# A change to a kernel

A Trainium2 kernel in Tile for eight cores. Each change is traced through the code before it is run; then its result is given, and at the end why.

## The inputs

From the reference program:

~~~python
D_MODEL = 1024
BATCH = 1
SEQ = 256
DEPTH = 2
N_A_LAYERS = DEPTH // 2
N_B_LAYERS = DEPTH - N_A_LAYERS
A_CHUNK = 128
A_GROUPS = 8
A_WIDTH = 2 * D_MODEL
A_GROUP_DIM = A_WIDTH // A_GROUPS
B_HEADS = 16
B_HEAD_DIM = D_MODEL // B_HEADS
B_BLOCK = 256
B_TOPK = 3
B_QCHUNK = 32
N_EXPERTS = 64
TOP_K = 8
N_GROUPS = 8
TOPK_GROUPS = 4
EXPERT_DIM = 256
SHARED_DIM = 256
ROUTED_SCALE = 2.5
MOE_ROW_BLOCK = 128
RMS_EPS = 1e-6
LN_EPS = 1e-5
NEG_INF = -1e30
kernel_name = 'hybrid_gmlp_moba_moe_yoco'
_drawn_inputs = setup_float32
def setup_float32(seed: int = 0) -> dict:
    key = jax.random.key(0)
    ks = jax.random.split(key, 32)
    f32 = jnp.float32
    def nrm(k, shape, s):
        return jax.random.normal(k, shape, f32) * s
    D = D_MODEL
    return {
        'x': nrm(ks[0], (BATCH, SEQ, D), 1.0),
        'c': nrm(ks[1], (BATCH, D), 1.0),
        'ada_w': nrm(ks[2], (DEPTH, D, 6 * D), 0.2 * D ** -0.5),
        'ada_b': nrm(ks[3], (DEPTH, 6 * D), 0.02),
        'norm_mix': 1.0 + nrm(ks[4], (DEPTH, D), 0.02),
        'norm_ffn': 1.0 + nrm(ks[5], (DEPTH, D), 0.02),
        'a_w_in': nrm(ks[6], (N_A_LAYERS, D, 2 * A_WIDTH), D ** -0.5),
        'a_b_in': nrm(ks[7], (N_A_LAYERS, 2 * A_WIDTH), 0.02),
        'a_ln_g': 1.0 + nrm(ks[8], (N_A_LAYERS, A_WIDTH), 0.02),
        'a_ln_b': nrm(ks[9], (N_A_LAYERS, A_WIDTH), 0.02),
        'a_w_s': nrm(ks[10], (N_A_LAYERS, A_GROUPS, A_CHUNK, A_CHUNK), 0.5 * A_CHUNK ** -0.5),
        'a_b_s': 1.0 + nrm(ks[11], (N_A_LAYERS, A_GROUPS, A_CHUNK), 0.02),
        'a_w_out': nrm(ks[12], (N_A_LAYERS, A_WIDTH, D), A_WIDTH ** -0.5),
        'kv_norm': 1.0 + nrm(ks[13], (D,), 0.02),
        'kv_ada_w': nrm(ks[14], (D, 2 * D), 0.2 * D ** -0.5),
        'kv_ada_b': nrm(ks[15], (2 * D,), 0.02),
        'kv_w_k': nrm(ks[16], (D, D), D ** -0.5),
        'kv_w_v': nrm(ks[17], (D, D), D ** -0.5),
        'b_w_q': nrm(ks[18], (N_B_LAYERS, D, D), D ** -0.5),
        'b_w_o': nrm(ks[19], (N_B_LAYERS, D, D), D ** -0.5),
        'moe_router': nrm(ks[20], (DEPTH, D, N_EXPERTS), D ** -0.5),
        'moe_bias': nrm(ks[21], (DEPTH, N_EXPERTS), 0.01),
        'moe_w_gate': nrm(ks[22], (DEPTH, N_EXPERTS, D, EXPERT_DIM), D ** -0.5),
        'moe_w_up': nrm(ks[23], (DEPTH, N_EXPERTS, D, EXPERT_DIM), D ** -0.5),
        'moe_w_down': nrm(ks[24], (DEPTH, N_EXPERTS, EXPERT_DIM, D), EXPERT_DIM ** -0.5),
        'sh_w_gate': nrm(ks[25], (DEPTH, D, SHARED_DIM), D ** -0.5),
        'sh_w_up': nrm(ks[26], (DEPTH, D, SHARED_DIM), D ** -0.5),
        'sh_w_down': nrm(ks[27], (DEPTH, SHARED_DIM, D), SHARED_DIM ** -0.5),
        'final_norm': 1.0 + nrm(ks[28], (D,), 0.02),
    }
def setup_float32(seed=0):
    import zlib
    import numpy as np
    out = dict(_drawn_inputs(seed))
    spreads = {}
    factors = {'norm_mix': 8.0,
     'norm_ffn': 3.374,
     'a_b_in': 8.0,
     'a_ln_g': 8.0,
     'a_ln_b': 8.0,
     'a_b_s': 8.0,
     'kv_norm': 8.0,
     'kv_ada_w': 3.145,
     'kv_ada_b': 8.0,
     'final_norm': 2.739}
    for name, (base, spread) in spreads.items():
        noise = np.random.default_rng([zlib.crc32(name.encode()), seed]).standard_normal(out[name].shape)
        drawn = base * np.exp(spread * noise) if base else spread * noise
        out[name] = __import__('jax').numpy.asarray(drawn.astype(out[name].dtype))
    for name, factor in factors.items():
        out[name] = (out[name] * factor).astype(out[name].dtype)
    return out
def setup_inputs():
    return {k: jnp.asarray(v).astype(jnp.bfloat16) for k, v in setup_float32(0).items()}
~~~

## The kernel

This version passes the check below.

~~~python
from contextlib import ExitStack
from concourse import mybir, bass
BF = mybir.dt.bfloat16
F16 = mybir.dt.float16
F32 = mybir.dt.float32
AF = mybir.ActivationFunctionType
ALU = mybir.AluOpType
AX = mybir.AxisListType
W = ("core_a", "core_b", "hbm")
G = [list(range(8))]
NEXP = 9
def input_shard_spec():
    return {
        "c": (None, W),
        "ada_w": (None, W, None),
        "kv_ada_w": (W, None),
        "a_ln_g": (None, W),
        "a_ln_b": (None, W),
        "a_w_s": (None, W, None, None),
        "a_b_s": (None, W, None),
        "a_w_out": (None, W, None),
        "kv_w_k": (None, W),
        "kv_w_v": (None, W),
        "b_w_q": (None, None, W),
        "b_w_o": (None, W, None),
        "moe_w_gate": (None, W, None, None),
        "moe_w_up": (None, W, None, None),
        "moe_w_down": (None, W, None, None),
        "sh_w_gate": (None, None, W),
        "sh_w_up": (None, None, W),
        "sh_w_down": (None, W, None),
    }
def kernel(tc, ins, outs):
    nc = tc.nc
    es = ExitStack()
    with es:
        cst = es.enter_context(tc.tile_pool(name="cst", bufs=1))
        exp = es.enter_context(tc.tile_pool(name="exp", bufs=NEXP))
        wk = es.enter_context(tc.tile_pool(name="wk", bufs=2))
        ps = es.enter_context(tc.tile_pool(name="ps", bufs=4, space=bass.MemoryType.PSUM))
        pacc = es.enter_context(tc.tile_pool(name="pacc", bufs=1, space=bass.MemoryType.PSUM))
        tiles = {}
        def T(shape, dt, name):
            if name not in tiles:
                tiles[name] = cst.tile(shape, dt, name=name)
            return tiles[name]
        def bank(name):
            return ps.tile([128, 512], F32, name=name, tag="bk")
        def bankh(name, dt=F16):
            return ps.tile([128, 1024], dt, name=name, tag="bk")
        def accs(name):
            return [pacc.tile([128, 512], F32, name=f"{name}{i}", tag=f"acc{i}") for i in range(4)]
        adaA_d = T([128, 8, 16], F32, "adaA_d")
        adaB_d = T([128, 8, 32], F32, "adaB_d")
        adaC_d = T([128, 8, 64], F32, "adaC_d")
        bn_d = T([128, 8, 12], F32, "bn_d")
        wt_d = [T([8, 8, 32], F16, f"wt_d{l}") for l in range(2)]
        XB = T([128, 4, 2048], F16, "XB")
        XD = T([128, 1, 2048], F16, "XD")
        def xv_(t, i):
            return t[:, i, :].rearrange("p (a b) -> p a b", a=8)
        ag_d = [xv_(XB, 0), xv_(XB, 1), xv_(XB, 0)]
        rs_d = [xv_(XB, 2), xv_(XB, 3), xv_(XB, 2), xv_(XD, 0)]
        fin_d = XB[0:32].rearrange("p a b -> p (a b)").bitcast(BF).rearrange("p (r d) -> p r d", r=8)
        shared = [adaA_d, adaB_d, adaC_d, bn_d, *wt_d, XB, XD]
        cc = es.enter_context(tc.collective(replica_groups=G, shared_outs=[t[:] for t in shared], sems=14))
        es.enter_context(tc.manual_schedule())
        semi = iter(cc.sems)
        def xchg(dst, src, **kw):
            s = next(semi)
            inc = cc.remote_dma_broadcast_einops(dst, src, remote_sem=s, **kw)
            cc.wait_inc(s, inc, acquire=[dst])
        def send(dst, src, **kw):
            s = next(semi)
            inc = cc.remote_dma_broadcast_einops(dst, src, remote_sem=s, **kw)
            return lambda: cc.wait_inc(s, inc, acquire=[dst])
        def ag(dst, src):
            xchg(dst, src, repeat="R p f -> S p R f")
        def agk(dst, src):
            xchg(dst.rearrange("p k (r t) -> p k r t", r=8), src, repeat="R p k f -> S p k R f")
        def a2a(dst, src):
            xchg(dst, src, rearrange="R p S f -> S p R f")
        SYNC = mybir.DependencyInfo(mybir.DependencyClass.Sync, mybir.DependencyReason.DATA)
        gates = []
        def gate(inst):
            gates.append(inst)
        def bulk(out, in_):
            i = nc.sync.dma_start(out=out, in_=in_)
            for g in gates:
                tc.add_manual_dep(i.ins, g.ins.name, SYNC, reason="pace")
            gates.clear()
            return i
        def warm(n, w=None):
            if n:
                p = bank(f"p_warm{len(warm_n)}")
                warm_n.append(1)
                for j in range(n):
                    nc.tensor.matmul(out=p[:, 0:128], lhsT=onesb[:], rhs=onesb[:], start=True, stop=True)
        warm_n = []
        early = [exp.tile([128, 6144], BF, name=f"early{i}", tag="ex") for i in range(2)]
        adw = exp.tile([128, 6144], BF, name="adw0", tag="ex")
        adw_src = ins["ada_w"][0]
        crow = T([1, 128], BF, "crow")
        bulk(crow[:], ins["c"][:, :])
        xt = early[0][:, 0:2048].rearrange("p (t d) -> p t d", t=2)
        xsrc = ins["x"][0].rearrange("(t p) d -> p t d", p=128)
        bulk(xt[:, 0, :], xsrc[:, 0, :])
        bulk(xt[:, 1, :], xsrc[:, 1, :])
        bulk(adw[:, 0:2048], adw_src[:, 0:2048])
        vec1 = T([128, 128], BF, "vec1")
        nc.scalar.dma_start(out=vec1[0:96, :], in_=ins["ada_b"].rearrange("l (r c) -> (l r) c", c=128))
        nc.scalar.dma_start(out=vec1[96:112, :], in_=ins["norm_mix"].rearrange("l (r c) -> (l r) c", c=128))
        nc.scalar.dma_start(out=vec1[112:128, :], in_=ins["norm_ffn"].rearrange("l (r c) -> (l r) c", c=128))
        pid_sp = nc.sync.partition_id()
        w_in = ins["a_w_in"][0].rearrange("(k p) n -> p k n", p=128)
        winu = early[1][:, 0:2048].rearrange("p (k n) -> p k n", k=8)
        winv = early[1][:, 2048:4096].rearrange("p (k n) -> p k n", k=8)
        wout = early[1][:, 4096:6144].rearrange("p (k n) -> p k n", k=2)
        bvrow = T([1, 256], BF, "bvrow")
        bulk(winv, w_in[:, :, bass.ds(pid_sp * 256 + 2048, 256)])
        bulk(bvrow[:], ins["a_b_in"][:, bass.ds(pid_sp * 256 + 2048, 256)])
        vec2 = T([38, 128], BF, "vec2")
        wsr = T([128, 128], BF, "wsr")
        bsrow = T([1, 128], BF, "bsrow")
        Lb = T([128, 256], BF, "Lb")
        xo = T([32, 1024], BF, "ob")
        bulk(wsr[:], ins["a_w_s"][0, 0])
        bulk(bsrow[:], ins["a_b_s"][0])
        bulk(Lb[:], ins["a_ln_b"][0:1, :].broadcast_to([128, 256]))
        b_in = ins["a_b_in"][0].rearrange("(r c) -> r c", c=128)
        bulk(vec2[36:38, :], b_in[bass.ds(pid_sp * 2, 2), :])
        bulk(vec2[32:34, :], ins["a_ln_g"][0].rearrange("(r c) -> r c", c=128))
        bulk(vec2[34:36, :], ins["a_ln_b"][0].rearrange("(r c) -> r c", c=128))
        bulk(vec2[0:16, :], ins["kv_ada_b"].rearrange("(r c) -> r c", c=128))
        bulk(vec2[16:24, :], ins["kv_norm"].rearrange("(r c) -> r c", c=128))
        bulk(vec2[24:32, :], ins["final_norm"].rearrange("(r c) -> r c", c=128))
        rt, mbias, shg, shu, shd = [], [], [], [], []
        for l in range(2):
            rt.append(T([128, 8, 64], BF, f"rt{l}"))
            mbias.append(T([32, 64], BF, f"mb{l}"))
            shg.append(T([128, 8, 32], BF, f"shg{l}"))
            shu.append(T([128, 8, 32], BF, f"shu{l}"))
            shd.append(T([32, 1024], BF, f"shd{l}"))
        def load_moe_small(l):
            bulk(rt[l][:], ins["moe_router"][l].rearrange("(k p) n -> p k n", p=128))
            bulk(mbias[l][:], ins["moe_bias"][l : l + 1, :].broadcast_to([32, 64]))
            bulk(shg[l][:], ins["sh_w_gate"][l].rearrange("(k p) n -> p k n", p=128))
            bulk(shu[l][:], ins["sh_w_up"][l].rearrange("(k p) n -> p k n", p=128))
            bulk(shd[l][:], ins["sh_w_down"][l])
        later = {}
        wts = [[], []]
        def stream():
            for l in range(2):
                for e in range(8):
                    t = exp.tile([128, 6144], BF, name=f"ex{l}{e}", tag="ex")
                    g = t[:, 0:2048].rearrange("p (k f) -> p k f", k=8)
                    u = t[:, 2048:4096].rearrange("p (k f) -> p k f", k=8)
                    d = t[:, 4096:6144].rearrange("p (f n) -> p f n", f=2)
                    wts[l].append((g, u, d))
                    yield bulk(g, ins["moe_w_gate"][l, e].rearrange("(k p) f -> p k f", p=128))
                    yield bulk(u, ins["moe_w_up"][l, e].rearrange("(k p) f -> p k f", p=128))
                    yield bulk(d, ins["moe_w_down"][l, e].rearrange("(f p) n -> p f n", p=128))
                if l == 0:
                    adw1 = exp.tile([128, 6144], BF, name="adw1", tag="ex")
                    later["ada"] = adw1
                    yield bulk(adw1[:, 0:2048], ins["ada_w"][1][:, 0:2048])
                    yield bulk(adw1[:, 2048:4096], ins["ada_w"][1][:, 2048:4096])
                    yield bulk(adw1[:, 4096:6144], ins["ada_w"][1][:, 4096:6144])
                    at = exp.tile([128, 6144], BF, name="attw", tag="ex")
                    later["kv"] = at[:, 0:2048]
                    yield bulk(at[:, 0:2048], ins["kv_ada_w"][:, :])
                    for j, (nm, src) in enumerate((("q", ins["b_w_q"][0]), ("k", ins["kv_w_k"]), ("v", ins["kv_w_v"]))):
                        t = at[:, 2048 + j * 1024 : 3072 + j * 1024].rearrange("p (k n) -> p k n", k=8)
                        later[nm] = t
                        yield bulk(t, src.rearrange("(k p) n -> p k n", p=128))
                    later["o"] = at[:, 5120:6144]
                    load_moe_small(1)
                    yield bulk(at[:, 5120:6144], ins["b_w_o"][0])
        st = stream()
        def feed(n):
            for _ in range(n):
                next(st, None)
        ident = T([128, 128], F16, "ident")
        identb = T([128, 128], BF, "identb")
        onesb = T([128, 128], BF, "onesb")
        one_row = T([1, 128], BF, "one_row")
        epsc = T([128, 1], F32, "epsc")
        mhalf = T([128, 2], F32, "mhalf")
        cmask = T([128, 128], BF, "cmask")
        sel = T([8, 8, 128], F16, "sel")
        nc.scalar.preload_act_table(AF.Gelu_apprx_tanh)
        nc.gpsimd.memset(ident[:], 0.0)
        nc.gpsimd.affine_select(out=ident[:], in_=ident[:], compare_op=ALU.not_equal, fill=1.0, base=0, pattern=[[-1, 128]], channel_multiplier=1)
        nc.vector.memset(onesb[:], 1.0)
        nc.vector.memset(one_row[:], 1.0)
        nc.vector.memset(epsc[:], 1e-6)
        nc.vector.memset(mhalf[:], -0.5)
        nc.vector.tensor_copy(out=identb[:], in_=ident[:])
        p = bank("p_c")
        nc.tensor.matmul(out=p[:, 0:1], lhsT=crow[:], rhs=one_row[:, 0:1], start=True, stop=True)
        cth = T([128, 1], F32, "cth")
        ccol = T([128, 1], F32, "ccol")
        csil = T([128, 1], F16, "csil")
        nc.vector.tensor_copy(out=ccol[:], in_=p[:, 0:1])
        nc.scalar.activation(out=cth[:], in_=ccol[:], func=AF.Tanh, scale=0.5)
        nc.vector.tensor_scalar(out=cth[:], in0=cth[:], scalar1=0.5, scalar2=0.5, op0=ALU.mult, op1=ALU.add)
        nc.vector.tensor_mul(out=csil[:], in0=cth[:], in1=ccol[:])
        warm(38)
        po = T([128, 8, 8, 32], F16, "po")
        jv = po[:].rearrange("p a b c -> p (a b c)").bitcast(BF)
        ssx = T([128, 2], F32, "ssx")
        rsx = T([128, 2], F32, "rsx")
        nc.scalar.activation(out=jv[:, 0:1024], in_=xt[:, 0, :], func=AF.Square, accum_out=ssx[:, 0:1])
        nc.vector.scalar_tensor_tensor(out=jv[:, 1024:2048], in0=xt[:, 1, :], scalar=1.0, in1=xt[:, 1, :], op0=ALU.mult, op1=ALU.mult, accum_out=ssx[:, 1:2])
        nc.vector.tensor_scalar(out=rsx[:], in0=ssx[:], scalar1=1.0 / 1024, scalar2=1e-6, op0=ALU.mult, op1=ALU.add)
        nc.gpsimd.tensor_tensor(out=rsx[:], in0=rsx[:], in1=mhalf[:], op=ALU.pow)
        def ada_part(dst_sb, wtile, c0, n, o0=0):
            p = bank(f"p_ada{c0}_{o0}")
            for j in range(n):
                nc.tensor.matmul(out=p[:, j : j + 1], lhsT=wtile[:, (c0 + j) * 128 : (c0 + j + 1) * 128], rhs=csil[:], start=True, stop=True)
            return nc.vector.tensor_copy(out=dst_sb[:, o0 : o0 + n], in_=p[:, 0:n])
        adaA_s = T([128, 16], F32, "adaA_s")
        gate(ada_part(adaA_s, adw, 0, 16))
        ag(adaA_d[:], adaA_s[:])
        bulk(winu, w_in[:, :, bass.ds(pid_sp * 256, 256)])
        bulk(adw[:, 2048:4096], adw_src[:, 2048:4096])
        dg = T([128, 2, 128], F16, "dg")
        for t in range(2):
            nc.vector.tensor_scalar(out=dg[:, t, :], in0=ident[:], scalar1=rsx[:, t : t + 1], scalar2=None, op0=ALU.mult)
        pv1 = bankh("p_v1", BF)
        nc.tensor.transpose(out=pv1[:, 0:128], in_=vec1[:], identity=identb[:])
        vc = T([128, 166], F32, "vc")
        nc.vector.tensor_copy(out=vc[:, 0:128], in_=pv1[:, 0:128])
        V2 = 128
        px = accs("px")
        def pxv(k):
            return px[k // 2][:, (k % 2) * 256 : (k % 2) * 256 + 256]
        KO = [0, 4, 1, 5, 2, 6, 3, 7]
        for k in KO:
            for t in range(2):
                nc.tensor.matmul(out=pxv(k)[:, t * 128 : (t + 1) * 128], lhsT=xt[:, t, k * 128 : (k + 1) * 128], rhs=dg[:, t, :], start=True, stop=True)
        warm(14)
        mod = T([128, 112], F32, "mod")
        def ada_sum(dst, c0, n, parts):
            t = wk.tile([128, 64], F32, name=f"as{c0}", tag="adas")
            nc.vector.tensor_reduce(out=t[:, 0:n], in_=dst[:].rearrange("p r c -> p c r"), axis=AX.X, op=ALU.add)
            for a, b0, m in parts:
                nc.vector.tensor_add(out=mod[:, c0 + a : c0 + a + m], in0=t[:, a : a + m], in1=vc[:, b0 : b0 + m])
        ada_sum(adaA_d, 0, 16, [(0, 0, 16)])
        Amix = T([128, 8], F32, "Amix")
        nc.vector.scalar_tensor_tensor(out=Amix[:], in0=mod[:, 8:16], scalar=1.0, in1=vc[:, 96:104], op0=ALU.add, op1=ALU.mult)
        h0 = early[0][:, 2048:4096].bitcast(F16).rearrange("p (t d) -> p t d", t=8)
        for k in KO:
            if k < 4:
                nc.vector.tensor_scalar(out=h0[:, k, :], in0=pxv(k), scalar1=Amix[:, k : k + 1], scalar2=mod[:, k : k + 1], op0=ALU.mult, op1=ALU.add)
            else:
                nc.scalar.activation(out=h0[:, k, :], in_=pxv(k), func=AF.Identity, scale=Amix[:, k : k + 1], bias=mod[:, k : k + 1])
        wT = T([128, 128], BF, "wT")
        p = bankh("p_ws", BF)
        nc.tensor.transpose(out=p[:, 0:128], in_=wsr[:], identity=identb[:])
        nc.vector.tensor_copy(out=wT[:], in_=p[:, 0:128])
        nc.gpsimd.affine_select(out=wT[:], in_=wT[:], compare_op=ALU.is_ge, fill=0.0, base=0, pattern=[[1, 128]], channel_multiplier=-1)
        ea = wk.tile([128, 2, 8, 128], BF, name="ea", tag="oh", bufs=1)[:].rearrange("p a b c -> p (a b c)")
        eb = wk.tile([128, 8, 256], F16, name="eb", tag="ohT", bufs=1)[:].rearrange("p a b -> p (a b)")
        v = ea[:, 0:1024].bitcast(F32).rearrange("p (a b) -> p a b", a=2)
        bst = T([128, 2, 6], F32, "bst")
        pg = [bank(f"p_gv{t}") for t in range(2)]
        for i, k in enumerate(KO):
            for t in range(2):
                nc.tensor.matmul(out=pg[t][:, 0:256], lhsT=h0[:, k, t * 128 : (t + 1) * 128], rhs=winv[:, k, :], start=(i == 0), stop=False)
        for t in range(2):
            nc.tensor.matmul(out=pg[t][:, 0:256], lhsT=one_row[:], rhs=bvrow[:], start=False, stop=True)
        for t in range(2):
            nc.scalar.activation(out=v[:, t, :], in_=pg[t][:, 0:256], func=AF.Gelu_apprx_tanh)
            gb = nc.vector.bn_stats(out=bst[:, t, :], in_=v[:, t, :])
        ag(bn_d[:], bst[:].rearrange("p a b -> p (a b)"))
        gate(gb)
        bulk(adw[:, 4096:6144], adw_src[:, 4096:6144])
        bulk(wout, ins["a_w_out"][0].rearrange("(d p) n -> p d n", p=128))
        bulk(xo[:], ins["x"][0, bass.ds(pid_sp * 32, 32), :])
        load_moe_small(0)
        nc.tensor.transpose(out=pv1[:, 128:166], in_=vec2[:], identity=identb[0:38, 0:38])
        nc.vector.tensor_copy(out=vc[:, 128:166], in_=pv1[:, 128:166])
        u = ea[:, 1024:1536].bitcast(F16).rearrange("p (a b) -> p a b", a=2)
        for d in range(2):
            p = bank(f"p_gu{d}")
            for k in range(8):
                nc.tensor.matmul(out=p[:, 0:256], lhsT=winu[:, k, d * 128 : (d + 1) * 128], rhs=h0[:, k, :], start=(k == 0), stop=(k == 7))
            nc.scalar.activation(out=u[:, d, :], in_=p[:, 0:256], func=AF.Gelu_apprx_tanh, bias=vc[:, V2 + 36 + d : V2 + 37 + d])
        Cb = eb[:, 0:512].bitcast(F32).rearrange("p (a b) -> p a b", a=2)
        p = bank("p_cb")
        for d in range(2):
            nc.tensor.matmul(out=p[:, d * 128 : (d + 1) * 128], lhsT=Lb[:, d * 128 : (d + 1) * 128], rhs=wT[:], start=True, stop=False)
            nc.tensor.matmul(out=p[:, d * 128 : (d + 1) * 128], lhsT=one_row[:], rhs=bsrow[:], start=False, stop=True)
        nc.scalar.copy(out=Cb.rearrange("p a b -> p (a b)"), in_=p[:, 0:256])
        nc.scalar.preload_act_table_set("natural_log_exp_and_others")
        vn = ea[:, 1536:2048].bitcast(F16).rearrange("p (a b) -> p a b", a=2)
        mv = T([128, 2, 2], F32, "mv")
        rs2 = T([128, 2], F32, "rs2")
        for t in range(2):
            nc.vector.bn_aggr(out=mv[:, t, :], in_=bn_d[:, :, t * 6 : (t + 1) * 6])
        nc.vector.tensor_scalar(out=rs2[:], in0=mv[:, :, 1], scalar1=1e-5, scalar2=None, op0=ALU.add)
        nc.gpsimd.tensor_tensor(out=rs2[:], in0=rs2[:], in1=mhalf[:], op=ALU.pow)
        for t in range(2):
            nc.vector.tensor_scalar(out=vn[:, t, :], in0=v[:, t, :], scalar1=mv[:, t, 0:1], scalar2=rs2[:, t : t + 1], op0=ALU.subtract, op1=ALU.mult)
        psv = [bank(f"p_sv{d}") for d in range(2)]
        warm(10)
        for t in range(2):
            for d in range(2):
                nc.tensor.matmul(out=psv[d][:, t * 128 : (t + 1) * 128], lhsT=vn[:, t, d * 128 : (d + 1) * 128], rhs=wT[:], start=True, stop=True)
        y = eb[:, 512:1024].rearrange("p (a b) -> p a b", a=2)
        for d in range(2):
            tmp = wk.tile([128, 2, 128], F32, name=f"svt{d}", tag="svt")
            nc.vector.scalar_tensor_tensor(
                out=tmp[:], in0=psv[d][:, 0:256].rearrange("p (a b) -> p a b", a=2), scalar=vc[:, V2 + 32 + d : V2 + 33 + d],
                in1=Cb[:, d : d + 1, :].broadcast_to([128, 2, 128]), op0=ALU.mult, op1=ALU.add)
            nc.vector.tensor_mul(out=y[:, d, :], in0=tmp[:].rearrange("p a b -> p (a b)"), in1=u[:, d, :])
        adaB_s = T([128, 32], F32, "adaB_s")
        gB = ada_part(adaB_s, adw, 16, 32)
        ag(adaB_d[:], adaB_s[:])
        gate(gB)
        feed(1)
        def evac_gate(acc, gcol, dst, between=None):
            sm = next(semi)
            inc = 0
            for half in range(2):
                last = {}
                for j in (0, 2, 1, 3):
                    D = half * 4 + j
                    o = po[:, :, D, :]
                    i = acc[D // 2][:, (D % 2) * 256 : (D % 2) * 256 + 256].rearrange("p (s t) -> p s t", s=8)
                    if j < 2:
                        last[0] = nc.vector.tensor_scalar(out=o, in0=i, scalar1=mod[:, gcol + D : gcol + D + 1], scalar2=None, op0=ALU.mult)
                    else:
                        last[1] = nc.scalar.activation(out=o, in_=i, func=AF.Copy, scale=mod[:, gcol + D : gcol + D + 1])
                inc += cc.remote_dma_broadcast_einops(
                    dst[:, :, half * 128 : half * 128 + 128], po[:, :, half * 4 : half * 4 + 4, :].rearrange("p s k t -> p s (k t)"),
                    remote_sem=sm, rearrange="R p S f -> S p R f")
            if between is not None:
                between()
            cc.wait_inc(sm, inc, acquire=[dst])
            gate(last[0])
            gate(last[1])
        xT_cur = [None]
        def exchange(dst, i, wn=13):
            def total():
                p = bank(f"p_rs{i}")
                nc.tensor.matmul(out=p[:, 0:256], lhsT=ident32[:], rhs=xT_cur[0][:].rearrange("p k t -> p (k t)"), start=True, stop=False)
                warm(wn)
                for r in range(8):
                    nc.tensor.matmul(out=p[:, 0:256], lhsT=ident[:], rhs=dst[:, r, :], start=False, stop=(r == 7))
                x2 = T([128, 8, 32], F32, f"xT{i % 2}")
                xT_cur[0] = x2
                xps[0] = p
            return total
        xps = [None]
        ident32 = T([128, 128], F32, "ident32")
        nc.vector.tensor_copy(out=ident32[:], in_=ident[:])
        acc = accs("acc_g")
        for d in range(2):
            for D in range(8):
                nc.tensor.matmul(out=acc[D // 2][:, (D % 2) * 256 : (D % 2) * 256 + 256], lhsT=wout[:, d, D * 128 : (D + 1) * 128], rhs=y[:, d, :], start=(d == 0 and D % 2 == 0), stop=(d == 1), skip_group_check=True)
        xT = T([128, 8, 32], F32, "xT1")
        p = bankh("p_xo", BF)
        for k in range(8):
            nc.tensor.transpose(out=p[:, k * 32 : (k + 1) * 32], in_=xo[:, k * 128 : (k + 1) * 128], identity=identb[0:32, 0:32])
        ada_sum(adaB_d, 16, 32, [(0, 16, 32)])
        Affn = [T([128, 8], F32, f"Affn{l}") for l in range(2)]
        evac_gate(acc, 16, rs_d[0])
        warm(20)
        s0 = exchange(rs_d[0], 0, 3)
        nc.vector.tensor_copy(out=xT[:].rearrange("p k t -> p (k t)"), in_=p[:, 0:256])
        nc.vector.scalar_tensor_tensor(out=Affn[0][:], in0=mod[:, 32:40], scalar=1.0, in1=vc[:, 112:120], op0=ALU.add, op1=ALU.mult)
        xT_cur[0] = xT
        nc.gpsimd.memset(sel[:], 0.0)
        nc.gpsimd.affine_select(out=sel[:], in_=sel[:], compare_op=ALU.not_equal, fill=1.0, base=0, pattern=[[-1, 8], [0, 128]], channel_multiplier=1)
        nc.gpsimd.memset(cmask[:], 0.0)
        nc.gpsimd.affine_select(out=cmask[:], in_=cmask[:], compare_op=ALU.is_ge, fill=-1e30, base=0, pattern=[[-1, 128]], channel_multiplier=1)
        feed(4)
        def bck(col):
            return col.unsqueeze(2).broadcast_to([128, 8, 32])
        def norm_mod(i, A, B):
            x, xp = xT_cur[0], xps[0]
            xpv = xp[:, 0:256].rearrange("p (k t) -> p k t", k=8)
            sq = wk.tile([128, 8, 32], BF, name=f"sq{i}", tag="sq")
            nc.scalar.activation(out=sq[:].rearrange("p k t -> p (k t)"), in_=xp[:, 0:256], func=AF.Square)
            p = bank(f"p_ss{i}")
            warm(5)
            for k in range(8):
                nc.tensor.matmul(out=p[:, 0:32], lhsT=onesb[:], rhs=sq[:, k, :], start=(k == 0), stop=(k == 7))
            rs = wk.tile([128, 32], F32, name=f"rs{i}", tag="rsr")
            src = x
            if A is not None:
                src = wk.tile([128, 8, 32], F32, name=f"nm{i}", tag="nm", bufs=1)
                nc.vector.tensor_mul(out=src[:], in0=xpv, in1=bck(A))
            nc.vector.tensor_copy(out=x[:], in_=xpv)
            nc.scalar.activation(out=rs[:], in_=p[:, 0:32], func=AF.Ln, scale=1.0 / 1024, bias=epsc[:])
            nc.scalar.activation(out=rs[:], in_=rs[:], func=AF.Exp, scale=-0.5)
            warm(12)
            h = T([128, 8, 32], F16, "hn")
            rb = rs[:].unsqueeze(1).broadcast_to([128, 8, 32])
            if B is None:
                gate(nc.vector.tensor_mul(out=h[:], in0=src[:], in1=rb))
                return h, None
            t2 = wk.tile([128, 8, 32], F32, name=f"nm2{i}", tag="nm2", bufs=1)
            nc.vector.tensor_mul(out=t2[:], in0=src[:], in1=rb)
            gate(nc.vector.tensor_add(out=h[:], in0=t2[:], in1=bck(B)))
            h32 = wk.tile([128, 8, 32], F32, name=f"h32{i}", tag="h32", bufs=1)
            hlo = wk.tile([128, 8, 32], F16, name=f"hlo{i}", tag="hlo", bufs=1)
            nc.vector.tensor_add(out=h32[:], in0=t2[:], in1=bck(B))
            nc.vector.tensor_sub(out=hlo[:], in0=h32[:], in1=h[:])
            return h, hlo
        def route(l, h, hlo):
            pr = bank(f"p_rt{l}")
            for i, part in enumerate((h, hlo)):
                for k in range(8):
                    nc.tensor.matmul(out=pr[0:32, 0:64], lhsT=part[:, k, :], rhs=rt[l][:, k, :], start=(i == 0 and k == 0), stop=(i == 1 and k == 7))
            warm(8)
            th = T([32, 64], F32, "th_")
            nc.scalar.activation(out=th[:], in_=pr[0:32, 0:64], func=AF.Tanh, scale=0.5)
            c2 = T([32, 64], F32, "c2_")
            s2 = T([32, 64], F32, "s2_")
            nc.vector.tensor_add(out=c2[:], in0=th[:], in1=b2s[l][:])
            nc.gpsimd.tensor_scalar(out=s2[:], in0=th[:], scalar1=1.0, scalar2=None, op0=ALU.add)
            m1 = T([32, 8], F32, "m1_")
            m2 = T([32, 8], F32, "m2_")
            eq = T([32, 8, 8], F32, "eq_")
            c2g = c2[:].rearrange("p (g e) -> p g e", e=8)
            nc.vector.tensor_reduce(out=m1[:], in_=c2g, axis=AX.X, op=ALU.max)
            nc.vector.tensor_tensor(out=eq[:], in0=c2g, in1=m1[:].unsqueeze(2).broadcast_to([32, 8, 8]), op=ALU.is_equal)
            nc.vector.scalar_tensor_tensor(out=eq[:], in0=eq[:], scalar=-1e30, in1=c2g, op0=ALU.mult, op1=ALU.add)
            nc.vector.tensor_reduce(out=m2[:], in_=eq[:], axis=AX.X, op=ALU.max)
            nc.vector.tensor_add(out=m1[:], in0=m1[:], in1=m2[:])
            Wm = T([32, 64], F32, "Wm_")
            mx = T([32, 2, 8], F32, "mx_")
            pen = T([32, 8], F32, "pen_")
            den = T([32, 1], F32, "den_")
            nc.vector.max(out=mx[:, 0, :], in_=m1[:])
            nc.vector.tensor_scalar(out=pen[:], in0=m1[:], scalar1=mx[:, 0, 3:4], scalar2=1.0, op0=ALU.is_ge, op1=ALU.subtract)
            nc.vector.scalar_tensor_tensor(out=c2g, in0=pen[:].unsqueeze(2).broadcast_to([32, 8, 8]), scalar=1e30, in1=c2g, op0=ALU.mult, op1=ALU.add)
            nc.vector.max(out=mx[:, 1, :], in_=c2[:])
            nc.vector.scalar_tensor_tensor(out=Wm[:], in0=c2[:], scalar=mx[:, 1, 7:8], in1=s2[:], op0=ALU.is_ge, op1=ALU.mult, accum_out=den[:])
            nc.vector.reciprocal(out=den[:], in_=den[:])
            Wl = T([32, 64], F16, "Wl_")
            nc.vector.tensor_scalar(out=Wl[:], in0=Wm[:], scalar1=den[:], scalar2=2.5, op0=ALU.mult, op1=ALU.mult)
            return Wl
        def send_w(l, Wl):
            p = bankh(f"p_wt{l}")
            for S in range(8):
                nc.tensor.transpose(out=p[0:8, S * 32 : (S + 1) * 32], in_=Wl[:, S * 8 : (S + 1) * 8], identity=ident[0:32, 0:32])
            wts_s = T([8, 8, 32], F16, "wts_")
            g = nc.vector.tensor_copy(out=wts_s[:].rearrange("p a b -> p (a b)"), in_=p[0:8, 0:256])
            a2a(wt_d[l][:], wts_s[:])
            gate(g)
            return wt_d[l][:].rearrange("p a b -> p (a b)")
        def prep_moe(l):
            nc.gpsimd.tensor_scalar(out=b2s[l][:], in0=mbias[l][:], scalar1=2.0, scalar2=1.0, op0=ALU.mult, op1=ALU.add)
        one8 = T([8, 1], F32, "one8")
        nc.vector.memset(one8[:], 1.0)
        iota1 = T([128, 128], F16, "iota1")
        nc.gpsimd.iota(iota1[:], [[1, 128]], base=1, channel_multiplier=0, allow_small_or_imprecise_dtypes=True)
        slot1 = T([128, 1], F32, "slot1")
        nc.gpsimd.iota(slot1[:], [[0, 1]], base=1, channel_multiplier=1, allow_small_or_imprecise_dtypes=True)
        b2s = [T([32, 64], F32, f"b2_{l}") for l in range(2)]
        def moe(l, agd, rsd, i, more1, more2):
            h, hlo = norm_mod(i, Affn[l][:], mod[:, 48 * l + 24 : 48 * l + 32])
            agk(agd, h[:])
            hv = agd
            nc.scalar.preload_act_table(AF.Silu)
            more1()
            Wl = route(l, h, hlo)
            p = bank(f"p_sh{l}")
            for j, w in enumerate((shg[l], shu[l])):
                for k in range(8):
                    nc.tensor.matmul(out=p[0:32, j * 256 : (j + 1) * 256], lhsT=w[:, k, :], rhs=hv[:, k], start=(k == 0), stop=(k == 7))
            sga = T([32, 256], F16, "sga_")
            sact = T([32, 256], F16, "sact_")
            nc.scalar.activation(out=sga[:], in_=p[0:32, 0:256], func=AF.Silu)
            htok = po[:].rearrange("p a b c -> p (a b c)").rearrange("p (t d) -> p t d", t=2)
            for t in range(2):
                ph = bankh(f"p_ht{l}{t}")
                for k in range(8):
                    nc.tensor.transpose(out=ph[:, k * 128 : (k + 1) * 128], in_=hv[:, k, t * 128 : (t + 1) * 128], identity=ident[:])
                if t == 0:
                    WT = send_w(l, Wl)
                    more2()
                nc.scalar.copy(out=htok[:, t, :], in_=ph[:])
            nc.vector.tensor_mul(out=sact[:], in0=sga[:], in1=p[0:32, 256:512])
            selT = T([8, 256], F32, "selT_")
            cum = T([8, 256], F32, "cum_")
            pos = T([8, 256], F16, "pos_")
            nc.vector.tensor_scalar(out=selT[:], in0=WT, scalar1=0.0, scalar2=None, op0=ALU.is_gt)
            nc.vector.tensor_tensor_scan(out=cum[:], data0=one8[:].broadcast_to([8, 256]), data1=selT[:], initial=0.0, op0=ALU.mult, op1=ALU.add)
            nc.vector.tensor_mul(out=pos[:], in0=cum[:], in1=selT[:])
            pt = T([128, 2, 8], F16, "pt_")
            cnt = T([1, 8], mybir.dt.int32, "cnt_")
            oh = wk.tile([128, 2, 8, 128], BF, name=f"oh{l}", tag="oh", bufs=1)
            def one_hot(es_, n):
                for t in range(2):
                    nc.vector.tensor_tensor(
                        out=oh[:, t, es_, :], in0=iota1[:].unsqueeze(1).broadcast_to([128, n, 128]),
                        in1=pt[:, t, es_].unsqueeze(2).broadcast_to([128, n, 128]), op=ALU.is_equal)
            a0 = wk.tile([128, 2, 256], F16, name=f"a0{l}", tag="a0", bufs=1)
            for f in range(2):
                pp = bank(f"p_d0{l}{f}")
                for j in range(2):
                    for k in range(8):
                        nc.tensor.matmul(out=pp[:, j * 256 : (j + 1) * 256], lhsT=wts[l][0][j][:, k, f * 128 : (f + 1) * 128], rhs=hv[:, k], start=(k == 0), stop=(k == 7))
                sg = wk.tile([128, 256], F16, name=f"sgd{l}{f}", tag="sg")
                nc.scalar.activation(out=sg[:], in_=pp[:, 0:256], func=AF.Silu)
                if f == 0:
                    nc.vector.tensor_mul(out=a0[:, 0, :], in0=sg[:], in1=pp[:, 256:512])
                    p = bankh(f"p_pt{l}")
                    for t in range(2):
                        nc.tensor.transpose(out=p[:, t * 8 : (t + 1) * 8], in_=pos[:, t * 128 : (t + 1) * 128], identity=ident[0:8, 0:8])
                    pn = bank(f"p_cnt{l}")
                    nc.tensor.matmul(out=pn[0:1, 0:8], lhsT=cum[:, 255:256], rhs=ident32[0:8, 0:8], start=True, stop=True)
                    nc.vector.tensor_copy(out=pt[:].rearrange("p a b -> p (a b)"), in_=p[:, 0:16])
                    nc.vector.tensor_scalar(out=cnt[:], in0=pn[0:1, 0:8], scalar1=1.0, scalar2=128.0, op0=ALU.max, op1=ALU.min)
                    one_hot(slice(1, 3), 2)
            sgl, ppl = sg, pp
            acc = accs(f"acc{l}")
            for D in range(8):
                nc.tensor.matmul(out=acc[D // 2][:, (D % 2) * 256 : (D % 2) * 256 + 256], lhsT=shd[l][:, D * 128 : (D + 1) * 128], rhs=sact[:], start=(D % 2 == 0), stop=False, skip_group_check=True)
            nc.vector.tensor_mul(out=a0[:, 1, :], in0=sgl[:], in1=ppl[:, 256:512])
            one_hot(slice(3, 8), 5)
            pw0 = bank(f"p_w0{l}")
            nc.tensor.matmul(out=pw0[:, 0:256], lhsT=sel[:, 0, :], rhs=WT, start=True, stop=True)
            for f in range(2):
                nc.vector.tensor_mul(out=a0[:, f, :], in0=a0[:, f, :], in1=pw0[:, 0:256])
            regs = [nc.tensor.shape_register(e) for e in range(8)]
            def load_counts():
                _, vals = nc.values_load_multi_w_load_instructions(
                    cnt[:], engines=[mybir.EngineType.PE], min_val=1, max_val=128,
                    skip_runtime_bounds_check_because="the counts are clamped to 1..128 right before")
                for e in range(8):
                    nc.tensor.move_shape([regs[e]], [[(1, vals[e])]])
            def by_count(ap, e, on=True):
                return ap.shape_from_register(regs[e]) if on else ap
            ohT = wk.tile([128, 8, 256], F16, name=f"ohT{l}", tag="ohT", bufs=1)
            def scatter_matrix(e):
                p = bank(f"p_oT{l}{e}")
                nc.tensor.matmul(out=p[:, 0:256], lhsT=sel[:, e, :], rhs=pos[:], start=True, stop=True)
                nc.tensor.matmul(out=p[:, 256:512], lhsT=sel[:, e, :], rhs=WT, start=True, stop=True)
                wb = wk.tile([128, 256], F16, name=f"wb{l}{e}", tag="wb")
                nc.scalar.copy(out=wb[:], in_=p[:, 256:512])
                nc.vector.scalar_tensor_tensor(out=ohT[:, e, :], in0=p[:, 0:256], scalar=slot1[:], in1=wb[:], op0=ALU.is_equal, op1=ALU.mult)
            def gather(e):
                xg = wk.tile([128, 8, 128], BF, name=f"xg{l}{e}", tag="xg")
                for half in range(2):
                    p = bank(f"p_xg{l}{e}{half}")
                    for kk in range(4):
                        k = half * 4 + kk
                        o = p[:, kk * 128 : (kk + 1) * 128]
                        nc.tensor.matmul(out=o, lhsT=htok[:, 0, k * 128 : (k + 1) * 128], rhs=oh[:, 0, e, :], start=True, stop=False, skip_group_check=True)
                        nc.tensor.matmul(out=by_count(o, e, e > 1), lhsT=htok[:, 1, k * 128 : (k + 1) * 128], rhs=by_count(oh[:, 1, e, :], e, e > 1), start=False, stop=True, skip_group_check=True)
                    d = xg[:, half * 4 : half * 4 + 4, :].rearrange("p a b -> p (a b)")
                    if half:
                        nc.vector.tensor_copy(out=d, in_=p[:])
                    else:
                        nc.scalar.copy(out=d, in_=p[:])
                return xg
            def gu(e, xg):
                a = wk.tile([128, 2, 128], F16, name=f"act{l}{e}", tag="act")
                pp = bank(f"p_gu{l}{e}")
                for j in range(2):
                    for f in range(2):
                        o = pp[:, (j * 2 + f) * 128 : (j * 2 + f + 1) * 128]
                        w = wts[l][e][j]
                        nc.tensor.matmul(out=o, lhsT=w[:, 0, f * 128 : (f + 1) * 128], rhs=xg[:, 0, :], start=True, stop=False, skip_group_check=True)
                        for k in range(1, 8):
                            nc.tensor.matmul(out=o.shape_from_register(regs[e]), lhsT=w[:, k, f * 128 : (f + 1) * 128], rhs=xg[:, k, :].shape_from_register(regs[e]), start=False, stop=(k == 7), skip_group_check=True)
                sg = wk.tile([128, 256], F16, name=f"sg{l}{e}", tag="sg")
                nc.scalar.activation(out=sg[:], in_=pp[:, 0:256], func=AF.Silu)
                nc.vector.tensor_mul(out=a[:].rearrange("p a b -> p (a b)"), in0=sg[:], in1=pp[:, 256:512])
                return a
            def down(e, a):
                y = wk.tile([128, 1024], F16, name=f"y{l}{e}", tag="y")
                for half in range(2):
                    p = bank(f"p_y{l}{e}{half}")
                    for f in range(2):
                        nc.tensor.matmul(out=p[:], lhsT=a[:, f, :], rhs=wts[l][e][2][:, f, half * 512 : (half + 1) * 512], start=(f == 0), stop=(f == 1))
                    if half:
                        nc.vector.tensor_copy(out=y[:, 512:1024], in_=p[:])
                    else:
                        nc.scalar.copy(out=y[:, 0:512], in_=p[:])
                return y
            def combine(e, y):
                for D in range(8):
                    nc.tensor.matmul(out=acc[D // 2][:, (D % 2) * 256 : (D % 2) * 256 + 256], lhsT=y[:, D * 128 : (D + 1) * 128], rhs=ohT[:, e, :], start=False, stop=(e == 7), skip_group_check=True)
            xgs, acts, ys = {}, {}, {}
            for step in range(1, 11):
                if step < 8:
                    xgs[step] = gather(step)
                    if step == 1:
                        load_counts()
                    scatter_matrix(step)
                if step == 1:
                    for D in range(8):
                        for f in range(2):
                            nc.tensor.matmul(out=acc[D // 2][:, (D % 2) * 256 : (D % 2) * 256 + 256], lhsT=wts[l][0][2][:, f, D * 128 : (D + 1) * 128], rhs=a0[:, f, :], start=False, stop=False, skip_group_check=True)
                if 1 <= step - 1 < 8:
                    acts[step - 1] = gu(step - 1, xgs[step - 1])
                if 1 <= step - 2 < 8:
                    ys[step - 2] = down(step - 2, acts[step - 2])
                if l == 0 and step == 2:
                    feed(5)
                if 1 <= step - 3:
                    combine(step - 3, ys[step - 3])
                if step == 8:
                    mid_hook(l)
            nc.scalar.preload_act_table_set("natural_log_exp_and_others")
            evac_gate(acc, 48 * l + 40, rsd, mid_hook2 if l == 0 else None)
            return exchange(rsd, i)
        prep_moe(0)
        s0()
        Aq = T([128, 8], F32, "Aq")
        Akv = T([128, 8], F32, "Akv")
        B16 = T([128, 16], F16, "B16")
        qb = T([128, 3], F32, "qb")
        wf = {}
        def mid_hook(l):
            if l:
                return
            adaC_s = T([128, 64], F32, "adaC_s")
            ada_part(adaC_s, later["ada"], 0, 48)
            ada_part(adaC_s, later["kv"], 0, 16, 48)
            adaC_w.append(send(adaC_d[:], adaC_s[:], repeat="R p f -> S p R f"))
        adaC_w = []
        def mid_hook2():
            adaC_w[0]()
            ada_sum(adaC_d, 48, 64, [(0, 48, 48), (48, V2, 16)])
            nc.vector.scalar_tensor_tensor(out=Affn[1][:], in0=mod[:, 80:88], scalar=1.0, in1=vc[:, 120:128], op0=ALU.add, op1=ALU.mult)
            nc.vector.scalar_tensor_tensor(out=Aq[:], in0=mod[:, 56:64], scalar=1.0, in1=vc[:, 104:112], op0=ALU.add, op1=ALU.mult)
            nc.vector.scalar_tensor_tensor(out=Akv[:], in0=mod[:, 104:112], scalar=1.0, in1=vc[:, V2 + 16 : V2 + 24], op0=ALU.add, op1=ALU.mult)
            nc.vector.tensor_copy(out=B16[:, 0:8], in_=mod[:, 48:56])
            nc.vector.tensor_copy(out=B16[:, 8:16], in_=mod[:, 96:104])
            p = bank("p_qb")
            for j, (nm, b0) in enumerate((("q", 0), ("k", 8), ("v", 8))):
                for k in range(8):
                    nc.tensor.matmul(out=p[:, j : j + 1], lhsT=later[nm][:, k, :], rhs=B16[:, b0 + k : b0 + k + 1], start=(k == 0), stop=(k == 7))
            nc.vector.tensor_copy(out=qb[:], in_=p[:, 0:3])
            prep_moe(1)
        s1 = moe(0, ag_d[0], rs_d[1], 1, lambda: feed(2), lambda: feed(20))
        feed(3)
        s1()
        xnn, _ = norm_mod(2, None, None)
        wait_xn = send(ag_d[1].rearrange("p k (r t) -> p k r t", r=8), xnn[:], repeat="R p k f -> S p k R f")
        for nm in ("q", "k", "v"):
            wf[nm] = later[nm].bitcast(F16)
        nc.vector.tensor_mul(out=wf["q"], in0=later["q"], in1=Aq[:].unsqueeze(2).broadcast_to([128, 8, 128]))
        nc.gpsimd.tensor_mul(out=wf["k"], in0=later["k"], in1=Akv[:].unsqueeze(2).broadcast_to([128, 8, 128]))
        for k in range(8):
            nc.scalar.activation(out=wf["v"][:, k, :], in_=later["v"][:, k, :], func=AF.Copy, scale=Akv[:, k : k + 1])
        wait_xn()
        feed(7)
        xv = ag_d[1]
        qk = {}
        for j, nm in enumerate(("q", "k")):
            p = bank(f"p_{nm}")
            for k in range(8):
                nc.tensor.matmul(out=p[:, 0:256], lhsT=wf[nm][:, k, :], rhs=xv[:, k], start=(k == 0), stop=(k == 7))
            t = T([128, 256], F16, f"{nm}T")
            if j:
                nc.scalar.activation(out=t[:], in_=p[:, 0:256], func=AF.Identity, bias=qb[:, j : j + 1])
            else:
                nc.vector.tensor_scalar(out=t[:], in0=p[:, 0:256], scalar1=qb[:, j : j + 1], scalar2=0.125, op0=ALU.add, op1=ALU.mult)
            qk[nm] = t
        vt = T([128, 2, 128], F16, "vt")
        p = bank("p_vt")
        for t in range(2):
            for k in range(8):
                nc.tensor.matmul(out=p[:, t * 128 : (t + 1) * 128], lhsT=xv[:, k, 128 * t : 128 * t + 128], rhs=wf["v"][:, k, :], start=(k == 0), stop=(k == 7))
        pacc_a = accs("att")
        nmx = T([128, 4], F32, "nmx")
        den = T([128, 4], F32, "dens")
        combos = [(0, 0), (1, 0), (0, 1), (1, 1)]
        Ps, PTs = {}, {}
        for c, (hh, qt) in enumerate(combos):
            n = 128 * (qt + 1)
            sl = slice(hh * 64, hh * 64 + 64)
            pS = pacc_a[c]
            nc.tensor.matmul(out=pS[:, 0:n], lhsT=qk["q"][sl, qt * 128 : (qt + 1) * 128], rhs=qk["k"][sl, 0:n], start=True, stop=False, skip_group_check=True)
            nc.tensor.matmul(out=pS[:, n - 128 : n], lhsT=identb[:], rhs=cmask[:], start=False, stop=True, skip_group_check=True)
            nc.vector.tensor_reduce(out=nmx[:, c : c + 1], in_=pS[:, 0:n], axis=AX.X, op=ALU.max, negate=True)
            P = wk.tile([128, 256], F16, name=f"P{c}", tag="P", bufs=4)
            nc.scalar.activation(out=P[:, 0:n], in_=pS[:, 0:n], func=AF.Exp, bias=nmx[:, c : c + 1], accum_out=den[:, c : c + 1])
            Ps[c] = P
        nc.scalar.copy(out=vt[:].rearrange("p a b -> p (a b)"), in_=p[:, 0:256])
        pts = {}
        for c, (hh, qt) in enumerate(combos):
            n = 128 * (qt + 1)
            P = Ps[c]
            nc.vector.reciprocal(out=den[:, c : c + 1], in_=den[:, c : c + 1])
            nc.vector.tensor_scalar(out=P[:, 0:n], in0=P[:, 0:n], scalar1=den[:, c : c + 1], scalar2=None, op0=ALU.mult)
            pt = bankh(f"p_pt{c}")
            for j in range(qt + 1):
                nc.tensor.transpose(out=pt[:, j * 128 : (j + 1) * 128], in_=P[:, j * 128 : (j + 1) * 128], identity=ident[:])
            PT = wk.tile([128, 256], F16, name=f"PT{c}", tag="PT", bufs=4)
            PTs[c], pts[c] = PT, pt
            if c < 2:
                nc.scalar.copy(out=PT[:, 0:n], in_=pt[:, 0:n])
        nc.vector.tensor_copy(out=PTs[2][:], in_=pts[2][:, 0:256])
        nc.scalar.copy(out=PTs[3][:], in_=pts[3][:, 0:256])
        po_o = pacc_a[0]
        for c, (hh, qt) in enumerate(combos):
            sl = slice(hh * 64, hh * 64 + 64)
            for j in range(qt + 1):
                nc.tensor.matmul(out=po_o[sl, qt * 128 : (qt + 1) * 128], lhsT=vt[:, j, sl], rhs=PTs[c][:, j * 128 : (j + 1) * 128], start=(j == 0), stop=(j == qt), skip_group_check=True)
        oT = T([128, 256], F16, "oT")
        nc.vector.tensor_scalar(out=oT[:], in0=po_o[:, 0:256], scalar1=qb[:, 2:3], scalar2=None, op0=ALU.add)
        acc = accs("acc_o")
        for D in range(8):
            nc.tensor.matmul(out=acc[D // 2][:, (D % 2) * 256 : (D % 2) * 256 + 256], lhsT=later["o"][:, D * 128 : (D + 1) * 128], rhs=oT[:], start=True, stop=True)
        evac_gate(acc, 48 + 16, rs_d[2])
        feed(3)
        exchange(rs_d[2], 2)()
        s3 = moe(1, ag_d[2], rs_d[3], 3, lambda: feed(2), lambda: feed(100))
        gates.clear()
        s3()
        o, _ = norm_mod(4, vc[:, V2 + 24 : V2 + 32], None)
        p = bankh("p_fin")
        for k in range(8):
            nc.tensor.transpose(out=p[0:32, k * 128 : (k + 1) * 128], in_=o[:, k, :], identity=ident[:])
        ob = T([32, 1024], BF, "ob")
        nc.vector.tensor_copy(out=ob[:], in_=p[0:32, :])
        ag(fin_d, ob[:])
        nc.sync.dma_start(out=outs[0][0].rearrange("(r p) d -> p r d", p=32), in_=fin_d)
~~~

## The check

Each version is built for the chip and then run in the instruction-level simulator with its race detector on. The run must end, and the outputs must be finite and agree with the reference within bounds. A version can fail by a data race, a semaphore race, a deadlock, NaN or inf, wrong values, a read of memory that it has not written, or a refusal by the build. The simulator fills memory that was never written with NaN and refuses most reads of bytes that still belong to an earlier tile. Tile gives a tile its slot at its first write; tiles of one tag take their slots in the order in which the code first writes them, while other ready work may be reordered; a deadlock over slots is found when the kernel is built.

## Change 1, to the kernel above

~~~diff
--- before.py
+++ after.py
@@ -604,14 +604,14 @@
                 if 1 <= step - 2 < 8:
                     ys[step - 2] = down(step - 2, acts[step - 2])
                 if l == 0 and step == 2:
-                    feed(5)
+                    feed(4)
                 if 1 <= step - 3:
                     combine(step - 3, ys[step - 3])
                 if step == 8:
                     mid_hook(l)
             nc.scalar.preload_act_table_set("natural_log_exp_and_others")
             evac_gate(acc, 48 * l + 40, rsd, mid_hook2 if l == 0 else None)
-            return exchange(rsd, i)
+            return exchange(rsd, i, 45 if l == 0 else 13)
         prep_moe(0)
         s0()
         Aq = T([128, 8], F32, "Aq")
@@ -635,16 +635,15 @@
             nc.vector.scalar_tensor_tensor(out=Akv[:], in0=mod[:, 104:112], scalar=1.0, in1=vc[:, V2 + 16 : V2 + 24], op0=ALU.add, op1=ALU.mult)
             nc.vector.tensor_copy(out=B16[:, 0:8], in_=mod[:, 48:56])
             nc.vector.tensor_copy(out=B16[:, 8:16], in_=mod[:, 96:104])
-            p = bank("p_qb")
-            for j, (nm, b0) in enumerate((("q", 0), ("k", 8), ("v", 8))):
-                for k in range(8):
-                    nc.tensor.matmul(out=p[:, j : j + 1], lhsT=later[nm][:, k, :], rhs=B16[:, b0 + k : b0 + k + 1], start=(k == 0), stop=(k == 7))
-            nc.vector.tensor_copy(out=qb[:], in_=p[:, 0:3])
-            prep_moe(1)
         s1 = moe(0, ag_d[0], rs_d[1], 1, lambda: feed(2), lambda: feed(20))
-        feed(3)
+        feed(4)
         s1()
         xnn, _ = norm_mod(2, None, None)
+        p = bank("p_qb")
+        for j, (nm, b0) in enumerate((("q", 0), ("k", 8), ("v", 8))):
+            for k in range(8):
+                nc.tensor.matmul(out=p[:, j : j + 1], lhsT=later[nm][:, k, :], rhs=B16[:, b0 + k : b0 + k + 1], start=(k == 0), stop=(k == 7))
+        nc.vector.tensor_copy(out=qb[:], in_=p[:, 0:3])
         wait_xn = send(ag_d[1].rearrange("p k (r t) -> p k r t", r=8), xnn[:], repeat="R p k f -> S p k R f")
         for nm in ("q", "k", "v"):
             wf[nm] = later[nm].bitcast(F16)
@@ -653,6 +652,7 @@
         for k in range(8):
             nc.scalar.activation(out=wf["v"][:, k, :], in_=later["v"][:, k, :], func=AF.Copy, scale=Akv[:, k : k + 1])
         wait_xn()
+        prep_moe(1)
         feed(7)
         xv = ag_d[1]
         qk = {}
~~~

### Trace

1. Hunks in order.
   - Hunk 1a: `feed(5)` at step 2 of `moe(0)` becomes `feed(4)`. This touches the `exp` ring (tag `ex`, 9 slots), the sync queue and the `later` dictionary.
   - Hunk 1b: `exchange(rsd, i, 45 if l == 0 else 13)` changes the warm count for `p_rs1`. It touches PE and one `bk` bank.
   - Hunk 2a: the `p_qb` block and `prep_moe(1)` leave `mid_hook2`.
   - Hunk 2b: `feed(3)` after `moe(0)` becomes `feed(4)`.
   - Hunk 2c: the `p_qb` block returns after `norm_mod(2, None, None)`, before `send`. It touches one `bk` bank, `B16`, `qb` and `later["q"/"k"/"v"]`.
   - Hunk 3: `prep_moe(1)` runs after `wait_xn()`. It touches `mbias[1]` and `b2s[1]`.

2. Stream count. Layer 0 yields 8 x 3 = 24. Then come ada 25..27, kv 28, q 29, k 30, v 31 and o 32, followed by 24 for layer 1. Feeds before step 2 are 1 + 4 + 2 + 20 = 27, so the last yield is the third `adw1` part. The old `feed(5)` reached 32. The new `feed(4)` reaches 31, the `v` weights, and the generator is suspended there. The statements `later["o"] = ...` and `load_moe_small(1)` come after that yield, so they are not traced at step 2 any more. The later `feed(4)` gives 32 to 35: small loads and `o`, then g, u, d of `ex10`. Old: 32 + 3 = 35. The totals meet again before `s1()`.

3. Does anything between the two points read what moved? The mid hook at step 8 reads `later["ada"]` (yields 25..27) and `later["kv"]` (yield 28); both are written by then. `mid_hook2` now ends with the `B16` copies and names neither `later` nor `mbias`. Had `prep_moe(1)` stayed in `mid_hook2`, it would have read `mbias[1]` before any write; the hunk moves it after the `feed(4)` that runs `bulk(mbias[l][:], ...)`. `later["o"]` is first read in the `acc_o` loop, well after. `rt[1]`, `shg[1]`, `shu[1]`, `shd[1]` are read only in `moe(1)`. Closed.

4. Can the `exp` ring deadlock? First-write order is early0, early1, adw0, ex00..ex05 (slots 0..8), ex06 on early0, ex07 on early1, adw1 on adw0, attw on ex00, ex10 on ex01. The order is unchanged. attw is first written by the kv load in the step 2 feed, after the last reads of ex00: the gate and up reads in `p_d0`, and the down reads under `if step == 1`. ex10 is written after `moe(0)` has traced every read of ex01. The late `o` load goes into columns 5120:6144 of attw, whose slot was already taken; no new slot is requested. Every wait on the sync queue points at earlier code. Closed.

5. Gates. `send_w` appends `g`, and `more2`'s `feed(20)` clears it before step 2, so the shorter feed at step 2 has no gate to drop or carry. After `evac_gate` the list holds `last[0]` and `last[1]`. The first `bulk` of the new `feed(4)` is now `rt[1]` rather than ex10's gate weight (generator position 32), and takes both edges. They point to DVE and ACT instructions that need nothing from that DMA: PSUM `acc`, `mod` and `po`. The gate added by `norm_mod(2)` still goes to `feed(7)`. No cycle follows.

6. Warm 45. `exchange(dst, i, wn=13)` already takes the argument. The sequence is the `ident32` matmul into `p_rs1` with `start=True, stop=False`, then 45 matmuls into a separate `p_warm` bank, then eight accumulating ones. Could the warm matmuls clear the open group's bits? The Trainium skill (PSUM) says a `first_mm` clears bits only in the bank holding its output; `bankh` and `bank` tiles fill one bank each, so `p_rs1` keeps its bits. Each warm matmul rewrites 128 columns of its own tile, which nobody reads. Only time changes.

7. PSUM ring for tag `bk`, 4 slots, calling `p_rs1`'s slot a and supposing that the slots are reused in turn: p_rs1 a, warm(45) b, p_ss2 c, warm(5) d, warm(12) a. The last would then wait for the readers of `p_rs1`: the `Square` and `tensor_copy(out=x[:], in_=xpv)`, both traced before `warm(12)`, and with `A` None there is no third. Then, on the same supposition, p_qb b (warm, no reader), p_q c (p_ss2, read by `Ln`), p_k d, p_vt a, p_pt0 b, p_pt1 c, p_pt2 d, p_pt3 a.
   - Is p_pt3 stuck behind p_vt? Its reader `nc.scalar.copy(out=vt...)` is traced before the transposes loop and, on ACT, before the PT copies. It needs only PE work already issued.
   - p_pt0 needs the qb copy on DVE, which precedes the attention work.
   - p_pt2 and p_pt3 are read after the loop, and four slots hold all four.
   Closed with no cycle.

8. The moved `p_qb` block reads raw weights. `wf[nm] = later[nm].bitcast(F16)` then rewrites q, k and v in place, so a late qb matmul would see scaled float16 bits as bfloat16. Does the block precede the rewrite? Yes: it stands before `send`, and the `tensor_mul` and `activation` writes to `wf` come after `send`. They overlap the same tile bytes, so the write-after-read edges PE to DVE, GpSimd and ACT are tracked. The weights come from yields 29, 30 and 31, traced at step 2. `B16` is written in `mid_hook2`, which `evac_gate` calls inside `moe(0)`, and nothing else writes it. Operand types are those of the removed block.

9. Groups within `p_qb`: columns 0, 1, 2 run one after another, eight matmuls each with `start=(k == 0)`. Column 1's start clears the bank's bits but keeps data, and column 0's group has finished by then, so the values stay. `qb` is copied once after all three. Its readers are the q and k evacuations and `oT`, all later. DVE waits for these 24 matmuls before the q rewrite; PE waits for `B16` only, already done. No circular wait.

10. Name capture: `p` is rebound in the kernel's own scope, then again by `bank(f"p_{nm}")`. The nested functions that use `p` assign their own, so none picks this one up. `nm` is set by the next `for` before use.

11. Exchange semaphores: the order of `next(semi)` is evac of `moe(0)`, then the `xnn` send, unchanged, and the adaC wait still opens `mid_hook2`. Peers write `ag_d[1]` = `XB[:, 1]`, which has no earlier reader, so a changed arrival time finds no live data. `hn` is not rewritten between `norm_mod(2)` and the send; the qb block writes only PSUM and `qb`.

12. `prep_moe(1)` runs on GpSimd, SBUF to SBUF, `mbias[1]` into `b2s[1]`. The load is traced at yield 32 and the reader `route(1)` in `moe(1)`, so both tracked edges exist. It follows the GpSimd `wf["k"]` multiply, touching other bytes.

13. Weighing: the changes move work and keep its producers ahead of its readers. The riskiest new access is the `p_qb` read of weights rewritten in place, closed by its position before the `wf` loop on the same tile; next is `mbias[1]`, closed by `feed(4)` preceding the moved `prep_moe(1)`. No fault was found, so the forecast is that the version passes.

Verdict before the run: it passes the check (chance of passing: 94 in 100).

### Result

The version passed the check.

## Why change 1 passed

A near version read memory that it had not written, or went out of bounds:

~~~text
concourse.bass_interp.WorkerFailure: Worker process crashed during simulation: 1 (exit code 1), 2 (exit code 1), 3 (exit code 1), 4 (exit code 1), 5 (exit code 1), 6 (exit code 1), 7 (exit code 1), 8 (exit code 1)
Worker 1 raised RuntimeError: Attempt to read data for sbuf tensor mb1_159 (id: 31) accessed memory that's uninitialized
(The other workers' errors are in this exception's `raised`, and on stderr.)
~~~

From that version to this one:

~~~diff
--- before.py
+++ after.py
@@ -636,5 +636,4 @@
             nc.vector.tensor_copy(out=B16[:, 0:8], in_=mod[:, 48:56])
             nc.vector.tensor_copy(out=B16[:, 8:16], in_=mod[:, 96:104])
-            prep_moe(1)
         s1 = moe(0, ag_d[0], rs_d[1], 1, lambda: feed(2), lambda: feed(20))
         feed(4)
@@ -654,4 +653,5 @@
             nc.scalar.activation(out=wf["v"][:, k, :], in_=later["v"][:, k, :], func=AF.Copy, scale=Akv[:, k : k + 1])
         wait_xn()
+        prep_moe(1)
         feed(7)
         xv = ag_d[1]
~~~

The easiest break is the first read of `mbias[1]`. `feed(4)` at step 2 leaves the generator suspended at the yield of the `v` weights: feeds 1 + 4 + 2 + 20 + 4 = 31, and `load_moe_small(1)` stands after that yield. The load `bulk(mbias[l][:], ...)` for layer 1 is therefore traced only by the second `feed(4)`, after `moe(0)` returns.

In the near version `prep_moe(1)` still closed `mid_hook2`, which `evac_gate` calls inside `moe(0)`. Its `nc.gpsimd.tensor_scalar(out=b2s[l][:], in0=mbias[l][:], ...)` thus read the tile before any write of it was traced, so there was no earlier write to wait for. The message names that tile: `mb1_159`, "uninitialized". The code's order decides the case, and the message confirms it.

Here `prep_moe(1)` stands after `wait_xn()`, behind that `feed(4)`, so the read follows the load. The old `feed(5)` had reached 32 inside `moe(0)`, which protected the call in its old place.

The in-place rewrite of the weights is safe too: the `p_qb` matmuls read the raw `later` weights before the `wf` multiplies overwrite them, and `later["v"]` exists from yield 31.

The trace in hindsight. Step 3 decided it: it said that `prep_moe(1)` left in `mid_hook2` "would have read `mbias[1]` before any write", which the near run shows. Step 2's counts of 27, 31, 32 and 35 recount correctly.

Step 6 is false in "nobody reads" only if its tile had a reader; `warm` has none, so it stands.

Steps 4 and 7 are false in their slot orders, because a tile takes its slot at its first write. In step 4, `bulk(adw[:, 0:2048], ...)` writes `adw0` before the `winv` load writes `early1`, so the order is early0, adw0, early1; `ex07` follows `adw0` and `adw1` follows `early1`. In step 7, `warm(5)` writes its bank before the first matmul into `p_ss2`, so it takes its slot ahead of `p_ss2`. The last reads of all these earlier tiles still stand in earlier code, so both steps' conclusion of no cycle holds.

Two smaller slips change nothing either. Step 5's "generator position 32" fits the `rt[1]` load, which runs on the way to yield 32; the gate weight of `ex10` is yield 33. Step 9's "PE waits for `B16` only" leaves out the loads of the q, k and v weights, which are also in earlier code.

The result settles the doubts about the `exp` and `bk` rings, the gates and the in-place rewrite, as far as the check tests them; a chip run is not run.

To carry over. When a change shortens a feed of a generator that issues loads, recount the yields and find which statements behind the suspended yield are now traced later. Then check that every reader of the tiles they write, hooks included, is traced after the feed that runs them.
